# A change to a kernel

A Trainium2 kernel in raw Bass. Each change is traced through the code before it is run; then its result is given, and at the end why.

## The inputs

From the reference program:

~~~python
D_MODEL = 1024
BATCH = 1
SEQ = 256
DEPTH = 2
HEAD_DIM = 64
MIX_WIDTH = D_MODEL
FOX_HEADS = MIX_WIDTH // (4 * HEAD_DIM)
MOBA_HEADS = MIX_WIDTH // (4 * HEAD_DIM)
RWKV_HEADS = MIX_WIDTH // (2 * HEAD_DIM)
FOX_WIDTH = FOX_HEADS * HEAD_DIM
MOBA_WIDTH = MOBA_HEADS * HEAD_DIM
RWKV_WIDTH = RWKV_HEADS * HEAD_DIM
RWKV_DECAY_LORA = 64
RWKV_ICLR_LORA = 64
RWKV_GATE_LORA = 160
RWKV_GN_EPS = 64e-5
FOX_IN = 3 * FOX_WIDTH + FOX_HEADS
MOBA_IN = 3 * MOBA_WIDTH
RWKV_IN = 3 * RWKV_WIDTH + RWKV_DECAY_LORA + RWKV_ICLR_LORA + RWKV_GATE_LORA
IN_WIDTH = FOX_IN + MOBA_IN + RWKV_IN
FOX_QBLOCK = 128
MOBA_BLOCK = 256
MOBA_TOPK = 3
MOBA_QCHUNK = 32
ROPE_THETA = 500000.0
ROPE_DIM = HEAD_DIM // 4
FFN_DIM = 2816
MEM_LEN = 256
XATTN_HEADS = 4
XATTN_HEAD_DIM = 128
XATTN_WIDTH = XATTN_HEADS * XATTN_HEAD_DIM
NORM_EPS = 1e-6
CONV_WIDTH = 512
CONV_KSIZE = 3
ATTN_HEADS = 8
ATTN_WIDTH = ATTN_HEADS * HEAD_DIM
IDX_HEADS = 8
IDX_DIM = 64
INDEX_TOPK = 256
Q_BLOCK = 128
def setup_inputs(seed=0):
    out = dict(first_inputs(seed))
    for name, value in second_inputs(seed + 1).items():
        if name != "x":
            out[name + "_2"] = value
    return out
def setup_inputs(seed=0):
    import zlib
    import numpy as np
    out = dict(_drawn_inputs(seed))
    spreads = {}
    factors = {'ffn1_norm': 2.978,
     'fox_q_gain': 8.0,
     'fox_k_gain': 8.0,
     'moba_q_gain': 8.0,
     'moba_k_gain': 8.0,
     'rwkv_k_k': 4.614,
     'rwkv_ln_w': 4.202,
     'rwkv_ln_b': 3.519,
     'xattn_norm': 8.0,
     'xattn_mem_norm': 8.0,
     'xattn_q_gain': 8.0,
     'xattn_k_gain': 8.0,
     'ffn2_norm': 3.615,
     'q_norm_g_2': 29.268,
     'k_norm_g_2': 32.713,
     'norm_g_2': 2.811,
     'pool_scale_2': 8.0}
    for name, (base, spread) in spreads.items():
        noise = np.random.default_rng([zlib.crc32(name.encode()), seed]).standard_normal(out[name].shape)
        drawn = base * np.exp(spread * noise) if base else spread * noise
        out[name] = __import__('jax').numpy.asarray(drawn.astype(out[name].dtype))
    for name, factor in factors.items():
        out[name] = (out[name] * factor).astype(out[name].dtype)
    return out
~~~

## The kernel

This version passes the check below. Parts that the changes do not touch are left out, as marked.

~~~python
import numpy as np
import concourse.bass as bass
from concourse import mybir
F32 = mybir.dt.float32
F32R = mybir.dt.float32r
BF16 = mybir.dt.bfloat16
I32 = mybir.dt.int32
ACT = mybir.ActivationFunctionType
ALU = mybir.AluOpType
AX = mybir.AxisListType.X
P = 128
S = 256
NT = S // P
# ... lines 14 to 19 left out
HD = 64
# ... lines 21 to 34 left out
PV_MUL, PV_MUK, PV_MUR, PV_MUV, PV_KA, PV_KK, PV_RK, PV_A0, PV_N = 42, 45, 49, 53, 57, 61, 65, 69, 73
# ... lines 36 to 82 left out
class Signal:
    def __init__(self, nc, name, values, known):
        self.sem, self.n, self.values, self.known = nc.alloc_semaphore(name), 0, values, known
    def mark(self, ins, *what):
        self.n += 1
        if self.known:
            assert self.values[what] == self.n, what
        else:
            assert what not in self.values, what
            self.values[what] = self.n
        ins.then_inc(self.sem, 1)
    def __call__(self, *what):
        return self.sem, self.values[what] if self.known else 1
    def last(self):
        return self.sem, self.n
# ... lines 98 to 103 left out
class Program:
    def __init__(self, nc, a, values, known):
# ... lines 106 to 114 left out
        self.rw_pe, self.rw_act, self.rw_dve, self.rw_pool = s["rw_pe"], s["rw_act"], s["rw_dve"], s["rw_pool"]
# ... lines 116 to 135 left out
        self.X = sb("x_res", [P, NT, D], F32)
# ... lines 137 to 144 left out
        self.PS = nc.alloc_psum_tensor("ps", [P, 8 * 512], F32)
        self.places1()
        self.places2()
    def bank(self, b, n=512, nb=1):
        return self.PS[:, b * 512:b * 512 + (n if nb == 1 else nb * 512)]
# ... lines 150 to 152 left out
    def mem(self, *shape):
        n = int(np.prod(shape))
        v = self.arena[:, self.top:self.top + n]
        self.top += n
        assert self.top <= self.arena_n, (self.top, self.arena_n)
        if len(shape) == 1:
            return v
        names = "abcd"[:len(shape)]
        return v.rearrange(f"p ({' '.join(names)}) -> p {' '.join(names)}", **dict(zip(names, shape)))
    def places1(self):
        self.top = 0
        self.XN, hsg = self.mem(NT, D), self.mem(2, NT, 256)
        self.H, self.SG = hsg[:, 0], hsg[:, 1]
# ... lines 166 to 175 stand in the diff
        self.LM = self.BK.rearrange("p a h k -> p (a h k)")[:, 0:3 * S].rearrange("p (i k) -> p i k", i=3)
        self.ZR = self.E2
        self.MK = self.mem(NT, 8, 4, HD)
        t2 = self.mem(2048)
        self.T2 = [t2[:, 1024 * t:1024 * (t + 1)].rearrange("p (a h c) -> p a h c", a=2, h=8) for t in range(NT)]
        self.XG = [xn[:, 1024 + 512 * t:1536 + 512 * t].rearrange("p (h c) -> p h c", h=8) for t in range(NT)]
        flat = lambda x: x.rearrange("p h k -> p (h k)")
        by_token = lambda x: flat(x).rearrange("p (t c) -> p t c", t=NT)
        self.VAL, self.BWE, self.KWE, self.Y, self.G = (self.SGW, by_token(self.AT),
                                                        self.EX.rearrange("p c x -> p (c x)")[:, 0:1024].rearrange(
                                                            "p (t c) -> p t c", t=NT),
                                                        by_token(self.KT), by_token(self.RT))
        self.RHS, self.U = flat(self.E2)[:, 0:512], flat(self.E2)[:, 512:1024]
        self.ST, self.STW = (flat(self.E3)[:, i * 512:(i + 1) * 512].rearrange("p (h c) -> p h c", h=4)
                             for i in range(2))
        lora = flat(self.LORA)
        self.P2, self.GN = lora[:, 0:1024].rearrange("p (t c) -> p t c", t=NT), lora[:, 1024:1536]
        sm = self.SM
        self.CS = sm[:, 128:160].rearrange("p (t a d) -> p t a d", t=NT, a=2)
# ... lines 195 to 201 stand in the diff
        self.mQK = turned.rearrange("p (h k) -> p h k", h=4)
        self.aQT = {True: self.mem(2, S), False: self.mQK[:, 0:2, :]}
        self.aKT = {True: self.mem(2, S), False: self.mQK[:, 2:4, :]}
        mk = self.MK.rearrange("p t h a c -> p (t h a c)")
        four = lambda x: x.rearrange("p (h k) -> p h k", h=4)
# ... lines 207 to 213 left out
        self.MEM = self.mem(8, S)
        both = self.MEM.rearrange("p k s -> p (k s)")
        self.rows_of_mem = self.BK.rearrange("p a h k -> p (a h k)").rearrange("p (t d) -> p t d", t=NT)
# ... lines 217 to 220 left out
        self.xQT, self.xSQ = self.mem(4, S), self.mem(4, S)
        self.xP = [self.mem(2, S) for i in range(4)]
        self.xPT = [self.mem(4 * P) for i in range(4)]
        self.xrq, self.xmx, self.xsm, self.xev = sm[:, 0:8], sm[:, 8:16], sm[:, 32:40], sm[:, 40:42]
        assert self.top <= end - 3072
    def places2(self):
        self.top = 0
        xn = self.mem(NT, D).rearrange("p a b -> p (a b)")
        self.slot = {n: self.mem(NT, 512) for n in SLOTS}
        self.ikw = self.mem(NT, 72)
        self.mg = [[self.mem(NT, 512) for h in range(2)] for branch in range(3)]
        self.rows2, self.PW, self.pv2 = self.mem(Q_N), self.mem(4, P), self.mem(PW_N)
        self.band = self.mem(4, BAND + P)
        self.sQT, self.sKT = (xn[:, i * 1024:(i + 1) * 1024].rearrange("p (h k) -> p h k", h=4) for i in range(2))
        self.sIQT, self.sIKT = self.mem(4, S), self.mem(S)
        flat = lambda n: self.slot[n].rearrange("p t c -> p (t c)")
        by4 = lambda n: flat(n).rearrange("p (k s) -> p k s", k=4)
        self.sSB = [flat("iq").rearrange("p (h k) -> p h k", h=8), self.mem(8, S)]
        self.sPT = [flat("k"), self.mem(16 * P)]
        self.sSQ = [self.sPT[1][:, i * 1024:(i + 1) * 1024].rearrange("p (t c) -> p t c", t=NT) for i in range(2)]
        self.turns = self.mem(3 * 512)
        self.score, self.M2 = ([self.mem(P * (t + 1)) for t in range(NT)] for i in range(2))
        self.SC, self.IK2 = self.SM[:, 128:384], self.SM[:, 256:512]
        self.ZT, self.BG, self.CV, self.POT = (by4(n) for n in ("cx", "cg", "cc", "ag"))
    def sp_program(self):
        sp = self.nc.sync
        turned = self.a["x_turned"].rearrange("p (k s) -> p k s", k=8)
        for u in range(RING):
            unit = self.a["stream"][u].rearrange("p (k n) -> p k n", k=2)
            sp.dma_start(self.XT[:, 2 * u:2 * u + 2, :], turned[:, 2 * u:2 * u + 2, :]).then_inc(self.s_turned[u], 16)
# ... lines 251 to 371 left out
    def pe_turn(self, key, cols, banks, ready, kt0=0):
        pe = self.nc.tensor
        for k, src in enumerate(cols):
            pe.wait_ge(*ready[k * len(ready) // len(cols)])
# ... lines 376 to 476 left out
        key, banks, last = (f, l), self.TURN_BANKS[f], NJ - 1
# ... lines 478 to 509 left out
        self.pe_ffn_out(last, 1, midway=(l, f, 1))
# ... lines 511 to 633 left out
    def act_cols(self, blk, l, g, unit, dst, col, bank, width=512, func=ACT.Copy):
# ... lines 635 to 638 left out
    def act_cols1(self, blk, l, g, unit, dst, col, bank, width=512, func=ACT.Copy):
# ... lines 640 to 643 left out
    def dve_cols(self, blk, l, g, unit, dst, col, bank, width=512):
# ... lines 645 to 648 left out
    def dve_head_norm(self, key, x, nh, hd, tmp, sm, m, gain=None):
# ... lines 650 to 653 left out
        m.mark(dve.tensor_reduce(sm, tmp.rearrange("p (h d) -> p h d", h=nh), AX, ALU.add), key, "sum")
        dve.wait_ge(*m.last())
        m.mark(dve.tensor_scalar(sm, sm, 1.0 / hd, EPS, ALU.mult, ALU.add), key, "mean")
    def dve_head_scale(self, key, x, nh, hd, sm, m, pooled, gain=None):
# ... lines 658 to 664 left out
    def pool_power(self, key, x, m, mean):
        pool = self.nc.gpsimd
        pool.wait_ge(*mean)
# ... lines 668 to 746 left out
    def act_mix_squares(self, l):
        act = self.nc.scalar
        for h in range(2):
            cols = slice(h * 512, (h + 1) * 512)
# ... lines 751 to 754 left out
    def dve_mix_scale(self, l):
# ... lines 756 to 758 left out
        dve.wait_ge(*self.mean_square(("mix", l), "sum"))
# ... lines 760 to 768 left out
    def act_mix_spread(self, l):
        act = self.nc.scalar
        act.wait_ge(*self.rw_pe("rms", l))
# ... lines 772 to 783 left out
    def pv(self, at, i, w=P):
        return self.PV[0:w, at + i:at + i + 1]
# ... lines 786 to 836 left out
    def pe_rw_lora(self, l):
# ... lines 838 to 845 left out
        for i in range(4):
            ins = pe.matmul(self.half((6, 7), i), W[0:64, 2, i * P:(i + 1) * P], self.LM[0:64, 2, :], start=True, stop=True,
                            skip_group_check=True)
# ... lines 849 to 853 left out
    def act_rw_lora(self, l):
        act, m = self.nc.scalar, self.rw_act
        for t in range(NT):
            act.wait_ge(*self.rw_pe("w", l, t))
            m.mark(act.activation(self.SGW[:, t, :], self.bank(4 + t), ACT.Sigmoid), "w", l, t)
        act.wait_ge(*self.rw_pe("a", l))
        for i in range(4):
            m.mark(act.activation(self.AT[:, i, :], self.half((6, 7), i), ACT.Sigmoid, bias=self.pv(PV_A0, i)), "a", l, i)
        act.wait_ge(*self.rw_pe("forget", l))
        m.mark(act.activation(self.Z[:, :, ZF:ZF + 4], self.bank(1)[:, S:S + 8].rearrange("p (t h) -> p t h", t=NT),
                              ACT.Copy), "forget", l)
    def pe_rw_cum(self, l, t):
        pe = self.nc.tensor
        pe.wait_ge(*(self.rw_act("a", l, 3) if t else self.rw_act("w", l, 1)))
        for i in range(4):
            ins = pe.matmul(self.bank(4 + 2 * t)[:, i * P:(i + 1) * P], self.SGW[:, t, i * P:(i + 1) * P],
                            self.c("cums"), start=True, stop=True, skip_group_check=True)
        self.rw_pe.mark(ins, "cum", l, t)
    def act_rw_decay(self, l, t):
        act, m = self.nc.scalar, self.rw_act
        src = self.bank(4 + 2 * t).rearrange("p (h c x) -> p h c x", h=4, c=2)
        chunks = lambda x: x.rearrange("p (h c) x -> p h c x", h=4)[:, :, 2 * t:2 * t + 2, :]
        by_chunk = self.E2.rearrange("p h (c x) -> p (h c) x", c=4)
        act.wait_ge(*self.rw_pe("cum", l, t))
        m.mark(act.activation(chunks(self.E1), src, ACT.Exp), "exp cum", l, t)
        m.mark(act.activation(chunks(by_chunk), src, ACT.Exp, scale=-1.0), "exp -cum", l, t)
# ... lines 880 to 888 left out
    def act_rw_keys(self, l):
        act, m = self.nc.scalar, self.rw_act
        for i in range(4):
            act.wait_ge(*self.rw_dve("mixed", "k", l, i))
            m.mark(act.activation(self.SQ[:, i, :], self.KT[:, i, :], ACT.Square, scale=self.pv(PV_KK, i)), "square", l, i)
    def act_rw_rates(self, l):
        act, m = self.nc.scalar, self.rw_act
        for i in range(4):
            m.mark(act.activation(self.KA[:, i, :], self.AT[:, i, :], ACT.Identity, scale=self.pv(PV_KA, i),
                                  bias=self.pv(PV_OMA, i)), "rate", l, i)
    def pe_rw_length(self, l):
        pe = self.nc.tensor
        pe.wait_ge(*self.rw_act("square", l, 3))
        for i in range(4):
            ins = pe.matmul(self.half((0, 1), i), self.c("head"), self.SQ[:, i, :], start=True, stop=True,
                            skip_group_check=True)
            if i % 2:
                self.rw_pe.mark(ins, "square sum", l, i // 2)
    def dve_rw_length(self, l):
        dve = self.nc.vector
        dve.wait_ge(*self.rw_pe("square sum", l, 1))
        for hp in range(2):
            self.rw_dve.mark(dve.tensor_scalar(self.SQ[:, 2 * hp:2 * hp + 2, :],
                                               self.bank(hp).rearrange("p (h k) -> p h k", h=2), 1e-24, None, ALU.max),
                             "square sum", l, hp)
    def act_rw_length(self, l):
        act, m = self.nc.scalar, self.rw_act
        act.wait_ge(*self.rw_dve("square sum", l, 1))
        m.mark(act.activation(self.SQ, self.SQ, ACT.Ln), "length log", l)
        act.wait_ge(*m("length log", l))
        for hp in range(2):
            m.mark(act.activation(self.SQ[:, 2 * hp:2 * hp + 2, :], self.SQ[:, 2 * hp:2 * hp + 2, :], ACT.Exp, scale=-0.5),
                   "length", l, hp)
    def dve_rw_rates(self, l):
# ... lines 923 to 925 left out
        m.mark(dve.tensor_tensor(self.BK[:, 1], self.KA, self.E2, ALU.mult), "rate e", l)
        m.mark(dve.tensor_tensor(self.AT, self.AT, self.E2, ALU.mult), "a e", l)
    def dve_rw_keys_k(self, l):
        dve, m = self.nc.vector, self.rw_dve
        dve.wait_ge(*m("rate e", l))
        dve.wait_ge(*m("mixed", "k", l, 3))
# ... lines 932 to 950 stand in the diff
        dve.wait_ge(*m("k w", l))
        dve.wait_ge(*self.rw_act("square", l, 3))
        m.mark(dve.tensor_tensor(self.KT, self.KT, self.KA, ALU.mult), "k", l)
    def dve_rw_queries(self, l):
        dve, m = self.nc.vector, self.rw_dve
# ... lines 956 to 962 stand in the diff
        for i in range(4):
            self.rw_act.mark(act.activation(self.RT[:, i, :], self.RT[:, i, :], ACT.Copy, scale=self.pv(PV_RK, i)),
                             "r k", l, i)
    def dve_rw_bonus(self, l):
        dve, m = self.nc.vector, self.rw_dve
        dve.wait_ge(*self.rw_act("r k", l, 3))
        dve.wait_ge(*m("k", l))
        m.mark(dve.tensor_tensor(self.RT, self.RT, self.KT, ALU.mult), "bonus", l)
    def dve_rw_end(self, l, part):
        dve, m = self.nc.vector, self.rw_dve
        wc = self.wc.unsqueeze(3).to_broadcast([P, 4, 4, HD])
        c4 = lambda x: x.rearrange("p h (c x) -> p h c x", c=4)
        dve.wait_ge(*self.rw_act("whole", l))
        if part == 0:
            dve.wait_ge(*m("a w", l))
            m.mark(dve.tensor_tensor(c4(self.E3), c4(self.BK[:, 0]), wc, ALU.mult), "b end", l)
        else:
            dve.wait_ge(*m("k w", l))
            m.mark(dve.tensor_tensor(c4(self.E2), c4(self.BK[:, 1]), wc, ALU.mult), "k end", l)
    def pe_rw_by_token(self, l, name, src, banks, need):
# ... lines 983 to 985 left out
        for t in range(NT):
            for i in range(4):
                ins = pe.transpose(self.bank(banks[t])[:, i * P:(i + 1) * P], src[:, i, t * P:(t + 1) * P], self.c("ident"))
            self.rw_pe.mark(ins, "by token", name, l, t)
    def act_rw_by_token(self, l, name, dst, banks):
        act = self.nc.scalar
        for t in range(NT):
            act.wait_ge(*self.rw_pe("by token", name, l, t))
            self.rw_act.mark(act.activation(dst[:, t, :], self.bank(banks[t]), ACT.Copy), "by token", name, l, t)
    def pe_rw_products(self, l, t, part):
        pe, m = self.nc.tensor, self.rw_pe
# ... lines 997 to 1001 left out
        for pair in range(part[0] // 2, part[-1] // 2 + 1):
            if t:
                for n in (2 * pair, 2 * pair + 1):
                    pe.wait_ge(*self.rw_dve("masked", l, 0, n))
            for i in range(2):
                for a in range(2):
                    for c in range(2):
                        cols = slice(t * P + c * HD, t * P + (c + 1) * HD)
                        for odd in range(2):
                            po = HD * odd
# ... lines 1012 to 1018 stand in the diff
        dve = self.nc.vector
        mask = self.c("mask4").unsqueeze(1).to_broadcast([P, 2, 256])
        for n in part:
            h0 = (0, 1, 4, 5)[n]
            dve.wait_ge(*self.rw_pe("products", l, t, n // 2))
            self.rw_dve.mark(dve.tensor_tensor(self.MK[:, t, h0:h0 + 3:2].rearrange("p h a c -> p h (a c)"),
# ... lines 1025 to 1028 left out
    def where(self, n):
        return self.c(n).bitcast(I32).unsqueeze(1).to_broadcast([P, 8, HD])
    def pool_rw_eye(self, l):
        pool = self.nc.gpsimd
        pool.wait_ge(*self.rw_dve("scaled", "v", l))
        eye = self.c("ident64").unsqueeze(1).to_broadcast([P, 8, HD])
        for t in range(NT):
            self.rw_pool.mark(pool.tensor_copy(self.T2[t][:, 0], eye), "eye", l, t)
    def dve_rw_inv0(self, l, t):
        dve, m, T = self.nc.vector, self.rw_dve, self.T2[t].rearrange("p a h c -> p a (h c)")
        low = self.c("lowT0").bitcast(I32).unsqueeze(1).to_broadcast([P, 4, HD])
        dve.wait_ge(*self.rw_pool("eye", l, t))
        dve.wait_ge(*m("masked", l, t, 3))
        for g in range(2):
            m.mark(dve.copy_predicated(self.T2[t][:, 0, 4 * g:4 * g + 4], low, self.MK[:, t, g::2, 0, :]), "TIT 0", l, t, g)
        dve.wait_ge(*m("TIT 0", l, t, 1))
        m.mark(dve.transpose(T[:, 1], T[:, 0]), "T", l, t, 0)
    def pe_rw_level(self, l, lv):
        pe, m = self.nc.tensor, self.rw_pe
        for t in range(NT):
            pe.wait_ge(*self.rw_dve("T", l, t, lv - 1))
            if lv == 1:
                pe.wait_ge(*self.rw_dve("masked", l, 1, 2 * t))
            for h in range(8):
                for c in range(2):
                    co = slice(c * HD, (c + 1) * HD)
                    ins = pe.matmul(self.x8(t)[co, h, :], self.MK[co, t, 2 * (h % 4) + h // 4, 0, :], self.T2[t][co, 1, h, :],
                                    start=True, stop=True, skip_group_check=True)
            m.mark(ins, "level x", l, t, lv)
        for t in range(NT):
            T, X = self.T2[t], self.XG[t]
# ... lines 1060 to 1062 left out
            for h in range(8):
                for c in range(2):
                    co = slice(c * HD, (c + 1) * HD)
                    pair = (T[co, 0, h, :], X[co, h, :]) if lv < 5 else (X[co, h, :], T[co, 0, h, :])
                    ins = pe.matmul(self.x8(t)[co, h, :], *pair, start=True, stop=True, skip_group_check=True)
            m.mark(ins, "level", l, t, lv)
    def act_rw_level(self, l, lv):
        act = self.nc.scalar
        for t in range(NT):
            act.wait_ge(*self.rw_pe("level x", l, t, lv))
            self.rw_act.mark(act.activation(self.XG[t], self.x8(t), ACT.Copy), "X", l, t, lv)
    def dve_rw_level(self, l, lv):
        dve, m = self.nc.vector, self.rw_dve
        for t in range(NT):
            T = self.T2[t].rearrange("p a h c -> p a (h c)")
            dve.wait_ge(*self.rw_pe("level", l, t, lv))
            m.mark(dve.copy_predicated(self.T2[t][:, int(lv < 5)], self.where(f"low{lv}" if lv < 5 else "up5"), self.x8(t)),
                   "T", l, t, lv)
            if lv < 5:
                dve.wait_ge(*m("T", l, t, lv))
                m.mark(dve.transpose(T[:, 0], T[:, 1]), "turned", l, t, lv)
    def rw_before(self, l, t, c):
        return self.rw_dve("state", l, t, c - 1) if c else self.rw_dve("state", l, t - 1, 1)
    def pool_rw_clear(self, l):
        pool = self.nc.gpsimd
# ... lines 1088 to 1141 stand in the diff
        for h in range(8):
            hc = slice(h * HD, (h + 1) * HD)
            if t == 0 and c:
# ... lines 1145 to 1157 stand in the diff
        self.rw_act.mark(act.activation(self.U[co, :], self.bank(5)[co, :], ACT.Copy), "u", l, t, c)
    def pool_rw_chunk(self, l, t, c):
        pool = self.nc.gpsimd
        if t or c:
            pool.wait_ge(*self.rw_before(l, t, c))
            wc = self.wc[:, :, 2 * t + c].unsqueeze(2).to_broadcast([P, 4, P])
            self.rw_pool.mark(pool.tensor_tensor(self.STW, self.ST, wc, ALU.mult), "decayed", l, t, c)
    def dve_rw_chunk(self, l, t, c):
# ... lines 1166 to 1169 left out
        dve.wait_ge(*self.rw_pe("state", l, t, c))
        ps = self.bank(6, 256).rearrange("p (h d) -> p h d", h=4)
        for g in range(2):
            po = slice(HD * g, HD * (g + 1))
            new = self.ST[po, :, HD * g:HD * (g + 1)]
            if t or c:
                ins = dve.tensor_tensor(new, self.STW[po, :, HD * g:HD * (g + 1)], ps[po], ALU.add)
            else:
                ins = dve.tensor_copy(new, ps[po])
        m.mark(ins, "state", l, t, c)
    def pe_rw_bonus(self, l, b):
        pe = self.nc.tensor
        pe.wait_ge(*self.at_dve(("moba", l, 1), "out"))
        pe.wait_ge(*self.rw_dve("bonus", l))
        for t in range(NT):
            for i in range(4):
                o = 8 * t + 2 * i
                ins = pe.matmul(self.bank(b)[:, o:o + 2], self.RT[:, i, t * P:(t + 1) * P], self.c("ones64"), start=True,
                                stop=True, skip_group_check=True)
        self.rw_pe.mark(ins, "bonus", l)
    def act_rw_bonus_out(self, l, b):
        act = self.nc.scalar
        act.wait_ge(*self.rw_pe("bonus", l))
        self.rw_act.mark(act.activation(self.bonus2, self.bank(b, 16), ACT.Copy), "bonus", l)
    def pe_rw_gate(self, l, t, b):
        pe, W, ts = self.nc.tensor, self.LORA, slice(t * P, (t + 1) * P)
        pe.wait_ge(*self.rw_act("low in", l, 2))
        pe.matmul(self.bank(b), self.LT1[:, ts], W[:, 1, :], start=True, stop=False)
        self.rw_pe.mark(pe.matmul(self.bank(b), self.LT0[64:96, ts], W[64:96, 2, :], start=False, stop=True), "gate", l, t)
    def act_rw_gate(self, l, t, b):
        act = self.nc.scalar
        act.wait_ge(*self.rw_pe("gate", l, t))
        self.rw_act.mark(act.activation(self.G[:, t, :], self.bank(b), ACT.Copy), "gate", l, t)
    def pool_rw_out(self, l, t):
        pool, m = self.nc.gpsimd, self.rw_pool
        x, g = self.P2[:, t, :], self.G[:, t, :]
        h3 = lambda x: x.rearrange("p (h d) -> p h d", h=8)
        pool.wait_ge(self.d_rows, 16 * (l + 1))
        pool.wait_ge(*self.rw_act("bonus", l))
        pool.wait_ge(*self.rw_act("by token", "v", l, t))
        pool.wait_ge(*self.rw_pe("gate", l, 1))
        m.mark(pool.tensor_tensor(h3(x), h3(self.VAL[:, t, :]), self.bonus[t].unsqueeze(2).to_broadcast([P, 8, HD]),
                                  ALU.mult), "out 0", l, t)
        pool.wait_ge(*m.last())
        m.mark(pool.tensor_tensor(x, x, self.rows[:, R_LB:R_LB + 512], ALU.add), "out 1", l, t)
        pool.wait_ge(*m.last())
# ... lines 1216 to 1231 stand in the diff
        m.mark(dve.tensor_reduce(ss, self.GN.rearrange("p (h d) -> p h d", h=8), AX, ALU.add), "gn squares", l, t)
        dve.wait_ge(*m.last())
        m.mark(dve.tensor_scalar(ss, ss, 1.0 / HD, GN_EPS, ALU.mult, ALU.add), "gn var", l, t)
        Y = self.Y[:, t, :]
        dve.wait_ge(*self.rw_pool("out 3", l, t))
        m.mark(dve.tensor_tensor(Y, Y, self.G[:, t, :], ALU.mult), "gn 0", l, t)
    def dve_rw_norm(self, l, t):
        dve, m, Y, ss = self.nc.vector, self.rw_dve, self.Y[:, t, :], self.var[t]
        y3 = Y.rearrange("p (h d) -> p h d", h=8)
        dve.wait_ge(*self.rw_pool(("gn rstd", l, t)))
        dve.wait_ge(*m("gn 0", l, t))
        m.mark(dve.tensor_tensor(y3, y3, ss.unsqueeze(2).to_broadcast([P, 8, HD]), ALU.mult), "gn 1", l, t)
        dve.wait_ge(*m.last())
# ... lines 1245 to 1251 stand in the diff
    def pool_rw_norm(self, l, t):
        self.pool_power(("gn rstd", l, t), self.var[t], self.rw_pool, self.rw_dve("gn var", l, t))
    def aq(self, fox):
        return 0 if fox else 256
    def at_columns(self, q):
# ... lines 1257 to 1259 left out
    def act_at_squares(self, l, q):
# ... lines 1261 to 1263 left out
        if not q:
            act.wait_ge(*self.at_dve("sum", l, True))
        self.at_act.mark(act.activation(self.asq.rearrange("p (t c) -> p t c", t=NT), self.at_columns(q), ACT.Square),
                         "squares", l, q)
    def dve_at_norm(self, l, q):
        dve, m, sm = self.nc.vector, self.at_dve, self.at_lengths(q)
        dve.wait_ge(*self.at_act("squares", l, q))
        m.mark(dve.tensor_reduce(sm, self.asq.rearrange("p (h d) -> p h d", d=HD), AX, ALU.add), "sum", l, q)
        dve.wait_ge(*m.last())
        m.mark(dve.tensor_scalar(sm, sm, 1.0 / HD, EPS, ALU.mult, ALU.add), "mean", l, q)
    def pool_at_norm(self, l, q):
        self.pool_power(("length", l, q), self.at_lengths(q), self.at_pool, self.at_dve("mean", l, q))
    def dve_at_scale(self, l, q):
        dve, m, x = self.nc.vector, self.at_dve, self.at_columns(q)
        x4 = x.rearrange("p t (h d) -> p t h d", d=HD)
        sm = self.at_lengths(q).rearrange("p (t h) -> p t h", t=NT)
        gain = R_GQ if q else R_GK
        dve.wait_ge(*self.at_pool(("length", l, q)))
        m.mark(dve.tensor_tensor(x4, x4, sm.unsqueeze(3).to_broadcast([P, NT, 8, HD]), ALU.mult), "scaled", l, q)
        dve.wait_ge(*m.last())
        dve.wait_ge(self.d_rows, 16 * (l + 1))
        m.mark(dve.tensor_tensor(x, x, self.rows[:, gain:gain + 512].unsqueeze(1).to_broadcast([P, NT, 512]), ALU.mult),
               "gained", l, q)
    def dve_at_rope(self, l, q):
# ... lines 1288 to 1291 left out
        cb, sb = (self.CS[:, :, i, :].unsqueeze(2).to_broadcast([P, NT, 4, 8]) for i in range(2))
# ... lines 1293 to 1300 left out
        dve.tensor_tensor(x1, x1, v[:, 0], ALU.subtract)
        m.mark(dve.tensor_tensor(x2, v[:, 2], v[:, 1], ALU.add), "roped", l, q)
# ... lines 1303 to 1357 left out
        m.mark(act.activation(ab, ab, ACT.Exp, scale=-1.0), "exp", l)
        act.wait_ge(*m.last())
        m.mark(act.activation(ab, ab, ACT.Ln, bias=1.0), "log", l)
# ... lines 1361 to 1391 left out
    def pe_at_logs(self, l):
# ... lines 1393 to 1395 left out
        for st in range(NT):
            for h in range(4):
                po, o = HD * (h % 2), h // 2 * S
                ins = pe.matmul(self.bank(7)[po:po + HD, o + st * P:o + S], self.LN[:, st, h:h + 1].to_broadcast([P, HD]),
                                self.c("cum")[:, st * S + st * P:(st + 1) * S], start=st == 0 and h < 2, stop=st == 1,
                                skip_group_check=True)
# ... lines 1402 to 1406 left out
    def pe_at_scores(self, l, fox, qt):
# ... lines 1408 to 1420 left out
        for h in range(4):
            hp, po = h // 2, HD * (h % 2)
            ins = pe.matmul(outs[h], self.aQT[fox][po:po + HD, hp, qs], self.aKT[fox][po:po + HD, hp, 0:nk], start=hp == 0,
                            stop=not fox, skip_group_check=True)
        for h in range(4 if fox else 0):
            r = HD * (h % 2)
            ins = pe.matmul(outs[h], self.c("cum")[r:r + 1, P:S], self.CR[r:r + 1, h // 2, 0:nk], start=False, stop=True,
                            skip_group_check=True)
# ... lines 1429 to 1458 left out
        before = {(True, 0): self.rw_act("exp -cum", l, 1), (True, 1): self.at_dve(("fox", l, 0), "out"),
                  (False, 0): self.at_dve(("moba", l, 0), "masked", 1)}
# ... lines 1461 to 1490 left out
    def dve_mem(self, l, part):
        dve, (hi, lo), (k, n) = self.nc.vector, self.mem_place(part), self.MEM_PARTS[part]
        dve.wait_ge(*self.turned_hi(("mem", l), part))
        self.turned_lo.mark(dve.tensor_tensor(lo, self.MEM[:, k:k + n, :], hi.bitcast(F32), ALU.subtract),
                            ("mem", l), part)
    def pe_kv(self, l, part, u):
        pe, n, b = self.nc.tensor, u, 2 if part else 0
        pe.wait_ge(*self.turned_lo(("mem", l), min(n, 2)))
# ... lines 1499 to 1505 left out
    def act_kv(self, l, part):
        act, m, b = self.nc.scalar, self.kv_act, 2 if part else 0
        if part == 0:
            act.wait_ge(*self.rstd(("mem", 0)))
# ... lines 1510 to 1513 left out
    def dve_kv_norm(self, l, part):
        dve, x, sm, m = self.nc.vector, self.kK.rearrange("p t c -> p (t c)"), self.SM[:, 400:408], self.kv_dve
# ... lines 1516 to 1564 left out
    def pe_xa_values(self, l, i):
# ... lines 1566 to 1570 left out
        for n in range(2):
            h = 2 * hp + n
            for k in range(NT):
                ins = pe.matmul(self.bank(hp)[:, n * S + t * P:n * S + (t + 1) * P], self.kV[:, k, h * P:(h + 1) * P],
                                self.xPT[i][:, (2 * n + k) * P:(2 * n + k + 1) * P], start=k == 0, stop=k == NT - 1,
                                skip_group_check=True)
        self.xa_pe.mark(ins, "values", l, i)
    def pe_xo(self, l, h, half, between=None):
# ... lines 1579 to 1667 left out
    def dve_xa_whole(self, l, i):
        dve, sm = self.nc.vector, self.xsm[:, 2 * i:2 * i + 2]
        dve.wait_ge(*self.xa_act("exp", l, i, 1))
        self.xa_dve.mark(dve.reciprocal(sm, sm), "whole", l, i)
    def pool_xa_probs(self, l, i):
        pool, sm = self.nc.gpsimd, self.xsm[:, 2 * i:2 * i + 2]
# ... lines 1674 to 1776 left out
    def pe_mix(self, l):
# ... lines 1778 to 1783 left out
        queries, keys, values = (self.pe_z(l, g) for g in (1, 2, 3))
        next(queries)
        next(queries)
        self.pe_rw_lora(l)
        next(queries)
        next(queries)
# ... lines 1790 to 1816 left out
        pe.wait_ge(*self.rw_dve("square sum", l, 1))
# ... lines 1818 to 1839 left out
        self.pe_rw_by_token(l, "b", self.E3, (5, 7), [self.rw_act("by token", "v", l, 1), self.rw_dve("b end", l)])
        self.pe_rw_level(l, 3)
        self.pe_rw_by_token(l, "k", self.E2, (5, 7), [self.rw_act("by token", "b", l, 1), self.rw_dve("k end", l)])
        self.pe_rw_level(l, 4)
        self.pe_rw_bonus(l, 3)
        self.pe_rw_gate(l, 0, 2)
# ... lines 1846 to 1852 stand in the diff
        self.pe_rw_state(l, 0, 0)
        self.pe_kv(l, 1, 0)
        self.pe_rw_rhs(l, 0, 1)
        self.pe_rw_early(l, 0, 1)
        self.pe_rw_u(l, 0, 1)
# ... lines 1858 to 1860 left out
        self.pe_rw_rhs(l, 1, 0)
        self.pe_rw_early(l, 1, 0)
        self.pe_rw_u(l, 1, 0)
        self.pe_kv(l, 1, 3)
        self.pe_rw_state(l, 1, 0)
# ... lines 1866 to 1872 stand in the diff
        self.pe_rw_state(l, 1, 1)
        for h in range(2):
            self.pe_wo_a(l, h, 0)
            self.pe_wo_a(l, h, 1)
        self.pe_turn(("wo_b", l), [[self.Y[:, t, k * P:(k + 1) * P] for t in range(NT)] for k in range(4)], (4, 5, 6, 7),
# ... lines 1878 to 1882 left out
    def act_mix(self, l):
# ... lines 1884 to 1920 left out
        self.act_rw_mix(l, "k", self.KT, PV_OMK)
# ... lines 1922 to 1930 left out
        self.act_rw_mix(l, "r", self.RT, PV_OMR)
# ... lines 1932 to 1982 left out
    def dve_mix(self, l):
# ... lines 1984 to 2019 left out
        self.dve_rw_mix(l, "k", self.KT, PV_MUK)
# ... lines 2021 to 2033 left out
        self.dve_rw_mix(l, "r", self.RT, PV_MUR)
# ... lines 2035 to 2064 left out
        self.dve_rw_bonus(l)
        self.dve_split(1)
        self.dve_rw_level(l, 4)
        self.dve_rw_level(l, 5)
        self.dve_split(1)
        self.dve_rw_chunk(l, 0, 0)
# ... lines 2071 to 2087 stand in the diff
        self.dve_split(1)
        self.dve_turn(("wo_b", l), 4, (4, 5, 6, 7), kt0=4)
        self.dve_split(3)
        for h in range(2):
            self.dve_add_half(l, "mix", h, (2 * h, 2 * h + 1), 1.0, self.unit(l, "wo_b") + 2 * h + 1)
            if h == 0:
                self.dve_early_turn("xa", l)
                self.dve_split(2)
    def pool_mix(self, l):
# ... lines 2097 to 2099 left out
        if l == 0:
            self.pool_rstd(("mem", 0), 1)
# ... lines 2102 to 2142 left out
    def pe_unit_keys(self):
# ... lines 2144 to 2147 left out
        for kt in range(8):
            h, low = hi[:, kt * 72:(kt + 1) * 72], lo[:, kt * 72:(kt + 1) * 72]
            pe.matmul(out, h, self.AHI[:, kt, :], start=kt == 0, stop=False, skip_group_check=True)
            pe.matmul(out, h, self.ALO[:, kt, :], start=False, stop=False, skip_group_check=True)
# ... lines 2152 to 2231 left out
    def dve_sp_mean(self, l, name):
        dve, m, i = self.nc.vector, self.sp_dve, ("k", "q").index(name)
        sm = self.SM[:, 16 * i:16 * i + 16]
        dve.wait_ge(*self.sp_act("squares", l, name))
        dve.wait_ge(*m.last())
        m.mark(dve.tensor_reduce(sm, self.sSQ[i].rearrange("p t (h d) -> p (t h) d", d=HD), AX, ALU.add), "sum", l, name)
        dve.wait_ge(*m.last())
        m.mark(dve.tensor_scalar(sm, sm, 1.0 / HD, EPS, ALU.mult, ALU.add), "mean", l, name)
# ... lines 2240 to 2273 left out
        bank, slot = (4 + h % 2, h // 2) if qt == 0 else (4 + 2 * (h // 4) + h % 2, (h // 2) % 2)
        return self.bank(bank)[:, slot * nk:(slot + 1) * nk], first
    def pe_sp_scores(self, l, qt, index):
# ... lines 2277 to 2285 left out
        A = self.sIQT if index else self.sQT
        for h in range(8):
            out, po = self.sp_rows(qt, h)
            B = self.sIKT if index else self.sKT[:, h // 2, :]
            ins = pe.matmul(out, A[po:po + HD, h // 2, qs], B[po:po + HD, 0:nk], start=True, stop=True,
                            skip_group_check=True)
# ... lines 2292 to 2301 left out
        for n, (ps, sb) in enumerate(self.sp_banks(qt)):
# ... lines 2303 to 2337 left out
        for n, (ps, sb) in enumerate(self.sp_banks(qt)):
# ... lines 2339 to 2378 left out
        for half in range(2):
# ... lines 2380 to 2411 left out
    def pe_pool_band(self, l, half):
# ... lines 2413 to 2418 left out
        for g in range(2 * half, 2 * half + 2):
            o, x = (g % 2) * S, self.slot["pu"][:, :, g * P:(g + 1) * P]
            pe.matmul(self.bank(3)[:, o:o + BAND], x[:, 0], self.band[:, g, 0:BAND], start=g % 2 == 0, stop=False,
                      skip_group_check=True)
            ins = pe.matmul(self.bank(3)[:, o + P:o + S], x[:, 1], self.band[:, g, BAND:], start=False, stop=True,
                            skip_group_check=True)
# ... lines 2425 to 2568 left out
        before = (DEPTH - 1, "ffn2") if l == 0 else (l - 1, "out")
# ... lines 2570 to 2639 left out
        for half in range(2):
# ... lines 2641 to 2885 left out
    def act_load_rows(self, l):
# ... lines 2887 to 2891 left out
        if l == 0:
            act.dma_start(self.rows_of_mem, a["mem"].rearrange("(t p) d -> p t d", p=P)).then_inc(self.d_memrows, 16)
        act.dma_start(self.rows, a["rows1"][l].to_broadcast([P, R_N])).then_inc(self.d_rows, 16)
# ... lines 2895 to 2904 left out
    def act_load2(self, l):
# ... lines 2906 to 2914 left out
        act.dma_start(self.rows2, a["rows2"][l].to_broadcast([P, Q_N])).then_inc(self.d_rows2, 16)
# ... lines 2916 to 2998 left out
    both = np.stack([w_in[:, :FFN].reshape(D, NJ, 256), w_in[:, FFN:].reshape(D, NJ, 256)], 2)
    both = both.reshape(4, 2, P, NJ, 512).transpose(3, 0, 2, 1, 4).reshape(NJ, 4, P, 1024)
# ... lines 3001 to 3077 left out
~~~

## The check

Each version is built for the chip and then run in the instruction-level simulator with its race detector on. The run must end, and the outputs must be finite and agree with the reference within bounds. A version can fail by a data race, a semaphore race, a deadlock, NaN or inf, wrong values, a read of memory that it has not written, or a refusal by the build. The simulator fills memory that was never written with NaN and refuses most reads of bytes that still belong to an earlier tile. The race detector takes semaphore waits and drains, with what follows from them, as order. Queue order serves between TensorE's matmuls and transposes, except in the row-tile case below; on another engine it does not order a compute instruction's write after an earlier compute instruction's read, whatever the distance. It also counts as data races, when nothing orders them, two engines on one PSUM bank and 32-partition quadrant, reads included; two matmuls from different row tiles of one tiling mode into one bank and quadrant; and two Pool instructions in which different Q7 cores both read or both write the same 16 partitions, the cores being counted from each operand's start partition. A wait on an engine's compute instruction covers its earlier compute instructions. Most reads of SBUF or PSUM bytes last written under another tensor's name are refused, padding included.

## Change 1, to the kernel above

~~~diff
--- before.py
+++ after.py
@@ -166,10 +166,11 @@
         xn = self.XN.rearrange("p a b -> p (a b)")
         self.rows, self.LORA, self.PV, self.Z = self.mem(R_N), self.mem(3, 512), self.mem(96), self.mem(NT, ZN)
         self.LT0, self.LT1, self.wide = self.mem(S), self.mem(S), self.top
-        self.AR, self.BK = self.mem(2, 4, S), self.mem(2, 4, S)
+        ar, self.BK = self.mem(8, S), self.mem(2, 4, S)
+        self.AR = ar.rearrange("p (h t) (q x) -> p h (t q) x", h=4, q=4).rearrange("p h (c a) x -> p h c a x", a=2)
         self.EX, self.E2, self.E3 = self.mem(16, HD + 1), self.mem(4, S), self.mem(4, S)
         self.E1, self.EB = self.EX[:, :, 1:HD + 1], self.EX[:, :, 0:HD]
-        self.XT = self.AR.rearrange("p a h k -> p (a h) k")
+        self.XT = ar
         self.SGW, self.AT, self.KT, self.RT = self.mem(NT, 512), self.mem(4, S), self.mem(4, S), self.mem(4, S)
         self.VT, self.KA = (xn[:, i * 1024:(i + 1) * 1024].rearrange("p (h k) -> p h k", h=4) for i in range(2))
         self.SQ = hsg.rearrange("p a t b -> p (a t b)").rearrange("p (h k) -> p h k", h=4)
@@ -195,7 +196,8 @@
         self.LF, self.LN = (sm[:, o:o + 8].rearrange("p (t h) -> p t h", t=NT) for o in (176, 184))
         self.part = sm[:, 192:196]
         self.wc = sm[:, 224:240].rearrange("p (h c) -> p h c", h=4)
-        self.bonus, self.var, self.MU = ([sm[:, o + 8 * t:o + 8 * t + 8] for t in range(NT)] for o in (240, 256, 272))
+        self.bonus, self.var = ([sm[:, o + 8 * t:o + 8 * t + 8] for t in range(NT)] for o in (240, 256))
+        self.MU = [[sm[:, o + 8 * t:o + 8 * t + 8] for o in (272, 408)] for t in range(NT)]
         self.bonus2 = sm[:, 240:256]
         two = lambda x: x.rearrange("p (h k) -> p h k", h=2)
         turned = hsg.rearrange("p a t b -> p (a t b)")
@@ -932,19 +934,21 @@
         m.mark(dve.tensor_tensor(self.BK[:, 1], self.BK[:, 1], self.KT, ALU.mult), "k w", l)
     def dve_rw_keys(self, l):
         dve, m = self.nc.vector, self.rw_dve
-        A, B, K = self.AR[:, 0], self.BK[:, 0], self.KT
+        A, B, K = self.AR[:, :, :, 0, :], self.BK[:, 0], self.KT
+        chunks = lambda x: x.rearrange("p (c x) -> p c x", c=4)
         for i in range(4):
             if i % 2 == 0:
                 dve.wait_ge(*self.rw_act("length", l, i // 2))
-            m.mark(dve.scalar_tensor_tensor(A[:, i, :], K[:, i, :], self.pv(PV_KK, i), self.SQ[:, i, :], ALU.mult,
+            m.mark(dve.scalar_tensor_tensor(A[:, i], chunks(K[:, i, :]), self.pv(PV_KK, i), chunks(self.SQ[:, i, :]), ALU.mult,
                                             ALU.mult), "kk", l, i)
         dve.wait_ge(*m("a e", l))
         dve.wait_ge(*m.last())
-        m.mark(dve.tensor_tensor(B, A, self.AT, ALU.mult), "b w", l)
+        split = lambda x: x.rearrange("p h (c x) -> p (h c) x", c=4)
+        by_chunk = self.AR.rearrange("p h c a x -> p (h c) a x")[:, :, 0, :]
+        m.mark(dve.tensor_tensor(split(B), by_chunk, split(self.AT), ALU.mult), "b w", l)
         dve.wait_ge(*self.rw_act("exp cum", l, 1))
         dve.wait_ge(*self.rw_pool("ones", l))
         dve.wait_ge(*m.last())
-        by_chunk = A.rearrange("p h (c x) -> p (h c) x", c=4)
         m.mark(dve.scalar_tensor_tensor(by_chunk, by_chunk, -1.0, self.EB, ALU.mult, ALU.mult), "a w", l)
     def dve_rw_keys_end(self, l):
         dve, m = self.nc.vector, self.rw_dve
@@ -956,7 +960,8 @@
         dve.wait_ge(*self.rw_act("exp cum", l, 1))
         dve.wait_ge(*m("mixed", "r", l, 3))
         by_chunk = lambda x: x.rearrange("p h (c x) -> p (h c) x", c=4)
-        m.mark(dve.tensor_tensor(by_chunk(self.AR[:, 1]), by_chunk(self.RT), self.E1, ALU.mult), "r w", l)
+        queries = self.AR.rearrange("p h c a x -> p (h c) a x")[:, :, 1, :]
+        m.mark(dve.tensor_tensor(queries, by_chunk(self.RT), self.E1, ALU.mult), "r w", l)
     def act_rw_bonus(self, l):
         act = self.nc.scalar
         act.wait_ge(*self.rw_dve("r w", l))
@@ -1012,7 +1017,7 @@
                             ins = pe.matmul(self.bank(4 + 2 * pair + odd)[c * HD:(c + 1) * HD,
                                                                           i * 256 + a * P:i * 256 + (a + 1) * P],
                                             self.BK[po:po + HD, a, 2 * pair + i, cols],
-                                            self.AR[po:po + HD, 0:2, 2 * pair + i, cols],
+                                            self.AR[po:po + HD, 2 * pair + i, 2 * t + c, :, :],
                                             start=True, stop=True, skip_group_check=True)
             m.mark(ins, "products", l, t, pair)
     def dve_rw_products(self, l, t, part):
@@ -1088,54 +1093,56 @@
         pool.wait_ge(*self.rw_pe("by token", "b", l, 1))
         self.rw_pool.mark(pool.memset(self.ST, 0.0), "clear", l)
     def rw_within(self, l, t, c, h, which, start):
-        co, hc = slice(c * HD, (c + 1) * HD), slice(h * HD, (h + 1) * HD)
-        return self.nc.tensor.matmul(self.bank(4 if which == 2 else 7)[co, hc], self.MK[co, t, h, which, :],
+        co, hc, o = slice(c * HD, (c + 1) * HD), slice(h * HD, (h + 1) * HD), HD * (which == 3)
+        return self.nc.tensor.matmul(self.bank((4, 7)[c])[o:o + HD, hc], self.MK[co, t, h, which, :],
                                      self.VAL[co, t, hc], start=start and h == 0, stop=False, skip_group_check=True)
+    def pe_rw_first(self, l):
+        pe = self.nc.tensor
+        pe.wait_ge(*self.rw_dve("T", l, 1, 5))
+        pe.wait_ge(*self.rw_act("by token", "v", l, 1))
+        pe.wait_ge(*self.rw_act("by token", "k", l, 1))
+        for h in range(8):
+            for half in range(2):
+                ins = self.rw_within(l, 0, half, h, 2, True)
+        self.rw_pe.mark(ins, "rhs", l, 0, 0)
     def pe_rw_rhs(self, l, t, c):
-        pe, m = self.nc.tensor, self.rw_pe
-        co, cols = slice(c * HD, (c + 1) * HD), slice(t * P + c * HD, t * P + (c + 1) * HD)
-        if t == 0 and c == 0:
-            pe.wait_ge(*self.rw_dve("T", l, 1, 5))
-            pe.wait_ge(*self.rw_act("by token", "v", l, 1))
-            for h in range(8):
-                for half in range(2):
-                    ins = self.rw_within(l, 0, half, h, 2, True)
-        else:
-            pe.wait_ge(*self.rw_before(l, t, c))
-            for i in range(4):
-                ins = pe.matmul(self.bank(4)[co, i * P:(i + 1) * P], self.AR[:, 0, i, cols], self.ST[:, i, :],
-                                start=False, stop=True, skip_group_check=True)
-        m.mark(ins, "rhs", l, t, c)
+        pe = self.nc.tensor
+        pe.wait_ge(*self.rw_before(l, t, c))
+        for i in range(4):
+            ins = pe.matmul(self.bank((4, 7)[c])[:, i * P:(i + 1) * P],
+                            self.AR[:, i, 2 * t + c, :, :].rearrange("p a x -> p (a x)"), self.ST[:, i, :],
+                            start=False, stop=True, skip_group_check=True)
+        self.rw_pe.mark(ins, "rhs", l, t, c)
     def pe_rw_early(self, l, t, c):
-        pe = self.nc.tensor
-        co, cols = slice(c * HD, (c + 1) * HD), slice(t * P + c * HD, t * P + (c + 1) * HD)
-        if t == 0 and c == 0:
-            pe.wait_ge(*self.rw_act("by token", "k", l, 1))
-        for h in range(8 if t == 0 or c == 0 else 0):
+        pe, co = self.nc.tensor, slice(c * HD, (c + 1) * HD)
+        for h in range(8):
             hc, po, i = slice(h * HD, (h + 1) * HD), HD * (h % 2), h // 2
             pe.matmul(self.bank(6)[po:po + HD, i * HD:(i + 1) * HD], self.KWE[co, t, hc], self.VAL[co, t, hc],
                       start=h < 2, stop=False, skip_group_check=True)
-        if t and c == 0:
-            pe.wait_ge(*self.rw_dve("gn centred", l, 0))
-        if t or c:
-            for i in range(4):
-                pe.matmul(self.bank(7)[co, i * P:(i + 1) * P], self.AR[:, 1, i, cols], self.ST[:, i, :],
-                          start=c == 0 and i == 0, stop=False, skip_group_check=True)
     def pe_rw_u(self, l, t, c):
         pe, co = self.nc.tensor, slice(c * HD, (c + 1) * HD)
         pe.wait_ge(*self.rw_act("rhs", l, t, c))
+        if t == 1 and c == 0:
+            pe.wait_ge(*self.rw_dve("gn centred", l, 0, 1))
         for h in range(8):
             hc = slice(h * HD, (h + 1) * HD)
+            if c == 0:
+                self.rw_within(l, t, 1, h, 3, True)
+            elif t == 0:
+                self.rw_within(l, 0, 0, h, 3, False)
             ins = pe.matmul(self.bank(5)[co, hc], self.T2[t][co, 0, 4 * (h % 2) + h // 2, :], self.RHS[co, hc], start=True,
                             stop=True, skip_group_check=True)
-            self.rw_within(l, t, 1 - c, h, 3, c == 0)
         self.rw_pe.mark(ins, "u", l, t, c)
     def pe_rw_state(self, l, t, c):
         pe, co = self.nc.tensor, slice(c * HD, (c + 1) * HD)
         pe.wait_ge(*self.rw_act("u", l, t, c))
+        if t == 0 and c:
+            pe.wait_ge(*self.rw_dve("gn centred", l, 0, 0))
         if t == 0 or c == 0:
             for h in range(8):
                 hc, po, i = slice(h * HD, (h + 1) * HD), HD * (h % 2), h // 2
+                if t == 0 and c:
+                    self.rw_within(l, 1, 0, h, 3, True)
                 ins = pe.matmul(self.bank(6)[po:po + HD, i * HD:(i + 1) * HD], self.BWE[co, t, hc], self.U[co, hc],
                                 start=False, stop=True, skip_group_check=True)
             self.rw_pe.mark(ins, "state", l, t, c)
@@ -1145,13 +1152,13 @@
                 self.rw_within(l, 1, 0, h, 2, True)
             if t and c == 0:
                 self.rw_within(l, 1, 1, h, 2, True)
-            ins = pe.matmul(self.bank(7)[co, hc], self.MK[co, t, h, 1, :], self.U[co, hc],
+            ins = pe.matmul(self.bank((4, 7)[c])[HD:P, hc], self.MK[co, t, h, 1, :], self.U[co, hc],
                             start=t == 0 and c == 0 and h == 0, stop=True, skip_group_check=True)
         self.rw_pe.mark(ins, "y", l, t, c)
     def act_rw_chunk_rhs(self, l, t, c):
         act, co = self.nc.scalar, slice(c * HD, (c + 1) * HD)
         act.wait_ge(*self.rw_pe("rhs", l, t, c))
-        self.rw_act.mark(act.activation(self.RHS[co, :], self.bank(4)[co, :], ACT.Copy), "rhs", l, t, c)
+        self.rw_act.mark(act.activation(self.RHS[co, :], self.bank((4, 7)[c])[0:HD, :], ACT.Copy), "rhs", l, t, c)
     def act_rw_chunk_u(self, l, t, c):
         act, co = self.nc.scalar, slice(c * HD, (c + 1) * HD)
         act.wait_ge(*self.rw_pe("u", l, t, c))
@@ -1216,16 +1223,19 @@
         pool.wait_ge(*self.rw_act("gate", l, t))
         m.mark(pool.tensor_tensor(x, x, g, ALU.mult), "out 2", l, t)
         m.mark(pool.tensor_tensor(g, g, self.rows[:, R_LW:R_LW + 512], ALU.mult), "out 3", l, t)
-    def dve_rw_centre(self, l, t):
-        dve, m, MU = self.nc.vector, self.rw_dve, self.MU[t]
-        h3 = lambda x: x.rearrange("p (h d) -> p h d", h=8)
-        dve.wait_ge(*self.rw_pe("y", l, t, 1))
-        m.mark(dve.tensor_reduce(MU, h3(self.bank(7)), AX, ALU.add), "gn sum", l, t)
-        dve.wait_ge(*m.last())
-        m.mark(dve.tensor_scalar(MU, MU, 1.0 / HD, None, ALU.mult), "gn mean", l, t)
-        dve.wait_ge(*m.last())
-        m.mark(dve.tensor_tensor(h3(self.Y[:, t, :]), h3(self.bank(7)), MU.unsqueeze(2).to_broadcast([P, 8, HD]),
-                                 ALU.subtract), "gn centred", l, t)
+    def dve_rw_centre(self, l, t, c):
+        dve, m, MU = self.nc.vector, self.rw_dve, self.MU[t][c][HD:P]
+        y = self.bank((4, 7)[c])[HD:P, :].rearrange("p (h d) -> p h d", h=8)
+        if t == 0 and c == 0:
+            dve.wait_ge(*self.rw_pe("u", l, 0, 1))
+        else:
+            dve.wait_ge(*self.rw_pe("y", l, t, c))
+        m.mark(dve.tensor_reduce(MU, y, AX, ALU.add), "gn sum", l, t, c)
+        dve.wait_ge(*m.last())
+        m.mark(dve.tensor_scalar(MU, MU, 1.0 / HD, None, ALU.mult), "gn mean", l, t, c)
+        dve.wait_ge(*m.last())
+        m.mark(dve.tensor_tensor(self.Y[c * HD:(c + 1) * HD, t, :].rearrange("p (h d) -> p h d", h=8), y,
+                                 MU.unsqueeze(2).to_broadcast([HD, 8, HD]), ALU.subtract), "gn centred", l, t, c)
     def dve_rw_squares(self, l, t):
         dve, m, ss = self.nc.vector, self.rw_dve, self.var[t]
         dve.wait_ge(*self.rw_act("gn square", l, t))
@@ -1245,7 +1255,7 @@
         m.mark(dve.tensor_tensor(Y, Y, self.P2[:, t, :], ALU.add), "out", l, t)
     def act_rw_norm(self, l, t):
         act = self.nc.scalar
-        act.wait_ge(*self.rw_dve("gn centred", l, t))
+        act.wait_ge(*self.rw_dve("gn centred", l, t, 1))
         if t:
             act.wait_ge(*self.rw_dve("gn squares", l, 0))
         self.rw_act.mark(act.activation(self.GN, self.Y[:, t, :], ACT.Square), "gn square", l, t)
@@ -1846,7 +1856,7 @@
         self.pe_rw_level(l, 5)
         pe.wait_ge(*self.rw_act("bonus", l))
         self.pe_rw_gate(l, 1, 3)
-        self.pe_rw_rhs(l, 0, 0)
+        self.pe_rw_first(l)
         self.pe_rw_early(l, 0, 0)
         self.pe_rw_u(l, 0, 0)
         self.pe_kv(l, 0, 3)
@@ -1866,7 +1876,6 @@
         self.pe_kv_keys(l, 0)
         self.pe_kv_keys(l, 1)
         self.pe_rw_rhs(l, 1, 1)
-        self.pe_rw_early(l, 1, 1)
         self.pe_wo_a_turn(l, 0)
         self.pe_rw_u(l, 1, 1)
         self.pe_wo_a_turn(l, 2)
@@ -2071,17 +2080,19 @@
         self.dve_split(1)
         self.dve_kv_norm(l, 0)
         self.dve_split(1)
+        self.dve_rw_centre(l, 0, 0)
         self.dve_rw_chunk(l, 0, 1)
-        self.dve_rw_centre(l, 0)
+        self.dve_rw_centre(l, 0, 1)
         self.dve_kv_norm(l, 1)
         self.dve_split(2)
         self.dve_rw_squares(l, 0)
         self.dve_rw_chunk(l, 1, 0)
+        self.dve_rw_centre(l, 1, 0)
         self.dve_split(1)
         self.dve_rw_norm(l, 0)
         self.dve_turn(("wo_a", l), 2, (2, 3))
         self.dve_turn(("wo_a", l), 2, (2, 3), kt0=2)
-        self.dve_rw_centre(l, 1)
+        self.dve_rw_centre(l, 1, 1)
         self.dve_rw_squares(l, 1)
         self.dve_split(1)
         self.dve_rw_norm(l, 1)
~~~

### Trace

1. Hunks in order.
   - `places1`: `ar` is `mem(8, S)`, the same 2048 elements; `AR` becomes a view [P, h4, c4, a2, x64]; `XT` is `ar`.
   - `MU`: four 8-column slots, at 272 and 280 for c=0 and at 408 and 416 for c=1.
   - `dve_rw_keys` and `dve_rw_queries`: access patterns for the new view.
   - Products: the moving operand is indexed by (h, chunk).
   - `rw_within`, `pe_rw_first`, `pe_rw_rhs`, `pe_rw_early`, `pe_rw_u`, `pe_rw_state`: chunk c owns bank 4 or 7, with rhs in rows 0-63 and y in rows 64-127.
   - `act_rw_chunk_rhs`: reads rows 0-63 of that bank.
   - `dve_rw_centre` and `act_rw_norm`: "gn centred" is keyed by (t, c).
   - `pe_mix` and `dve_mix`: call order; `pe_rw_early(l, 1, 1)` is gone.

2. View of AR. `"p (h t) (q x) -> p h (t q) x"` with h=4, q=4 gives t=2, x=64. The strides are t 256 and q 64, and 4·64=256, so (t q) merges to 8 at stride 64. Splitting by a=2 gives the offset 512h+128c+64a+x. The maximum is 1536+384+64+63=2047, inside `ar`. `A[:, i]` is [P,4,64] with steps 128 and 1, matching `chunks(K[:, i, :])`. In "p h c a x -> p (h c) a x", 4·128=512, so it merges; the a=0 and a=1 slices are [P,16,64], as are `split(B)`, `split(self.AT)` and `self.E1`. All start at partition 0.

3. Products for t=1, c=1, head pair row 3: the operand is `AR[po:po+64, 3, 3, :, :]`, 128 contiguous elements, a-part then r-part. Token 128+64 is chunk 3=2t+c. The output columns are unchanged, so the MK slots keep their meaning: 0 is b·a, 1 is b·r, 2 is k·a, 3 is k·r.

4. `pe_rw_first`. It writes bank 4 rows 0-63 (row tile 0) and bank 7 rows 0-63 (row tile 64), with start at h==0 for each. Is bank 7 free? Its last printed user is the "k" transpose pass with `(5, 7)`, and ACT drains it under `by token k, 1`. The new function waits `self.rw_act("by token", "k", l, 1)`, and "T" 5 for the levels. KWE for the next early call is covered by the same wait. Closed.

5. Chunk (0,0). ACT reads bank 4 rows 0-63 while PE runs early into bank 6. `pe_rw_u(0,0)` waits for that ACT, then writes slot 3 of chunk (0,1) to bank 7 rows 64-127 (start at h=0) and u to bank 5 rows 0-63. In `pe_rw_state(0,0)` y goes to bank 4 rows 64-127 with `start=t == 0 and c == 0 and h == 0`. The Trainium skill's PSUM page says the clear covers the bank on the quadrants written, so rows 0-63 keep their bits. Later heads find clear bits and overwrite.

6. Chunk (0,1). rhs waits "state" (0,0), then four matmuls with M=128 write bank 7, all rows, start=False. Bits are set in rows 0-63 by `pe_rw_first` and in rows 64-127 by u(0,0), so both halves accumulate: a·ST above, r·ST below. The stationary order a then x matches. ACT reads rows 0-63. u(0,1) then adds slot 3 of (0,0) to bank 4 rows 64-127, start=False, bits set by y(0,0). Thus y(0,0) is complete only at "u" (0,1), and `dve_rw_centre(0,0)` waits exactly `self.rw_pe("u", l, 0, 1)`. The final marked u matmul follows the last slot-3 matmul. The missing r·ST term is zero in the first chunk.

7. Does anything hit bank 4 while DVE centres (0,0)? `pe_rw_state(0,1)` starts slot 3 of (1,0) in bank 4 rows 64-127, behind `pe.wait_ge(*self.rw_dve("gn centred", l, 0, 0))`. Slot 2 of (1,0) enters rows 0-63 in its y loop, after ACT's rhs(0,0) read, which u(0,0) waited for. y(0,1) goes to bank 7 rows 64-127, start False, on set bits.

8. Chunk (1,0). rhs accumulates on bank 4, all rows, whose bits slots 2 and 3 have set. Meanwhile DVE centres (0,1) from bank 7, a different bank. u(1,0) restarts bank 7 rows 64-127 for (1,1), behind "gn centred" (0,1). state(1,0) starts slot 2 of (1,1) in bank 7 rows 0-63; ACT's rhs(0,1) read ended before u(0,1). y(1,0) adds to bank 4 rows 64-127; `dve_rw_centre(1,0)` waits "y" (1,0), and the printed PE calls after it put nothing in bank 4 until the `wo_b` turn.

9. Chunk (1,1). rhs is on bank 7, u has no slot left, and y is added and centred after "y" (1,1). The removed early call did nothing for KWE at (1,1) and only r·ST for y, which rhs now supplies. Each chunk receives slots 1, 2 and 3 once: slot 2 for (0,0), (0,1) in first, for (1,0) in state(0,1), for (1,1) in state(1,0); slot 3 for (0,1) in u(0,0), (0,0) in u(0,1), (1,0) in state(0,1), (1,1) in u(1,0).

10. Row tiles. Bank 4 takes only row tile 0 among the K=64 recurrence matmuls, bank 7 only row tile 64. The rhs matmul is K=128, another tiling mode, and queue order serves. In bank 6 the row tiles alternate by chunk, and the rhs wait on DVE "state" separates them. In the interleaved loops the opposite tiles go to different banks.

11. Operand legality. ACT reads PSUM from partition 0 and writes `RHS[co]` from partition 64 for c=1. DVE reads y and MU from 64 and writes Y from 0 for c=0. The starts are quadrant aligned with 64 partitions. The subtract has one PSUM tensor and one SBUF tensor, so neither the two-PSUM-input limit nor the quadrant clause for two SBUF inputs applies. The Trainium skill's model of held Vector instructions only delays such shifts.

12. MU columns 408-423: `dve_kv_norm` uses `SM[:, 400:408]`, ending at 408. SM reaches 512 by `self.SM[:, 256:512]`. Any use of 408-423 in left-out lines is unseen. Each MU is written by the reduce before it is read, with waits between.

13. Y aliases EX. Centring (0,0) now writes it earlier. EX readers "a w" and "r w" precede the products, and centring follows u(0,1), which follows all of them. `act_rw_norm` waits centred (t,1), after (t,0) on DVE, so both partition halves are present.

14. Deadlock? DVE order is chunk(0,0), kv_norm(0), split, centre(0,0), chunk(0,1), centre(0,1), then kv_norm(1), two splits and squares(0), chunk(1,0). PE needs state(0,0) from DVE for u(0,1); DVE needs u(0,1) for centred (0,0); PE state(0,1) needs that; DVE chunk(0,1) needs state(0,1). No cycle. PE u(1,0) needs centred (0,1), which needs y(0,1). The new dependence of state(0,1) on kv_norm(0) and one more split involves left-out PE lines 1858 to 1860; `pe_kv(l, 0, 3)` precedes it, and nothing printed closes a loop.

15. Weighing: bits, sums, bank owners and waits all close. The riskiest access is the restart of bank 4 rows 64-127 in `pe_rw_state(0,1)`, closed by the wait on "gn centred" (0,0). What remains is hidden use of SM 408-423 and the hidden split order. The forecast is a pass.

Verdict before the run: it passes the check (chance of passing: 85 in 100).

### Result

The version passed the check. It also gave the right result on a Trainium2 chip.

## Why change 1 passed

A near version failed with a data race:

~~~text
PsumBankConflict: PSUM bank conflict (core 0): DVE READ(ps) and the earlier PE WRITE(ps) both use PSUM bank 4, partitions 64-95, and nothing orders them: the earlier instruction is PE instruction #2041 and engine DVE is only synchronized with PE instructions through #2040.
Prior Instruction I-2363 :  PE Matmult out=[dt.float32@ps_set+264640:[[4096, 64], [1, 64]]] in=[dt.float32@arena_set+17980:[[31112, 64], [1, 64]], dt.float32@arena_set+23612:[[31112, 64], [1, 64]]] start_tensor_calc=False stop_tensor_calc=False tile_size=(64, 64) tile_position=(0, 64) 
[cut]
~~~

From that version to this one:

~~~diff
--- before.py
+++ after.py
@@ -1127,10 +1127,10 @@
         for h in range(8):
             hc = slice(h * HD, (h + 1) * HD)
-            ins = pe.matmul(self.bank(5)[co, hc], self.T2[t][co, 0, 4 * (h % 2) + h // 2, :], self.RHS[co, hc], start=True,
-                            stop=True, skip_group_check=True)
             if c == 0:
                 self.rw_within(l, t, 1, h, 3, True)
             elif t == 0:
                 self.rw_within(l, 0, 0, h, 3, False)
+            ins = pe.matmul(self.bank(5)[co, hc], self.T2[t][co, 0, 4 * (h % 2) + h // 2, :], self.RHS[co, hc], start=True,
+                            stop=True, skip_group_check=True)
         self.rw_pe.mark(ins, "u", l, t, c)
     def pe_rw_state(self, l, t, c):
~~~

The easiest place to break is the first centring. Chunk (0,0)'s y is finished not by its own "y" step but by eight slot-3 matmuls issued inside `pe_rw_u(l, 0, 1)` into bank 4, rows 64-127. `dve_rw_centre(l, 0, 0)` waits `self.rw_pe("u", l, 0, 1)`, and `rw_pe.mark` is attached to `ins`, the u matmul of the last head. The rule, from the stated check, is that a wait on an engine's compute instruction covers its earlier compute instructions, not later ones. The passing loop issues `self.rw_within(l, 0, 0, h, 3, False)` before `ins = pe.matmul(self.bank(5)...)`, so all eight are covered.

The near version issues the slot matmul after `ins`. Its last one, at h=7, therefore follows the marked instruction. The message fits: DVE reads bank 4, partitions 64-95, synchronized through PE #2040, while PE #2041 is the unordered write. Its tile position (0, 64), 64 by 64, is row tile 0 with output at column 64, which is chunk 0's slot 3. The message does not name the DVE line; the first reduce of centre (0,0) is the likely one. The later overwrite of the same rows is held by `pe.wait_ge(*self.rw_dve("gn centred", l, 0, 0))` in `pe_rw_state`.

The trace in hindsight. The forecast was right. Step 6 decided it: "The final marked u matmul follows the last slot-3 matmul", exactly the order that the near version lacks. Step 7 adds the reverse direction, the restart of the rows after the read.

Step 13 is false in "Y aliases EX". The tuple gives KWE the `EX` memory and Y `by_token(self.KT)`. The needed check is on readers of KT; the last printed one is the DVE "bonus" product, which `pe_rw_bonus` waits for before the recurrence, so the early write of Y is still ordered.

Steps 12 and 14 left doubts on unseen lines (other users of SM 408-423, the order of splits); step 8 spoke only of printed calls. The pass settles these for the check. Step 14 also miscounts the splits: a `self.dve_split(1)` stands on each side of `self.dve_kv_norm(l, 0)`, so the first centring, and with it `pe_rw_state(l, 0, 1)`, follows two splits and not one.

To carry over. When a matmul that completes a result is moved into a loop whose semaphore mark sits on another matmul, check that the marked instruction of the last trip is issued after it, since a wait covers only instructions up to the marked one.
